# A change to a kernel

A Trainium2 kernel in Tile. Each change is traced through the code before it is run; then its result is given, and at the end why.

## The inputs

From the reference program:

~~~python
D_MODEL = 2048
BATCH = 1
SEQ = 512
DEPTH = 2
CTX_LEN = 256
GRID_W = 64
EPS = 1e-6
NEG = -1e30
N_MOD = 3
A_HEADS = 4
A_DK = 128
A_DV = 128
A_WIDTH = A_HEADS * A_DV
B_HEADS = 4
B_DH = 128
B_WIDTH = B_HEADS * B_DH
C_Q_HEADS = 8
C_KV_HEADS = 2
C_DH = 128
C_WIDTH = C_Q_HEADS * C_DH
MIX_WIDTH = A_WIDTH + B_WIDTH + C_WIDTH
CHUNK = 64
CONV_WIDTH = 3
ATTN_BLOCK = 128
WINDOW = 128
ROPE_BASE = 10000.0
ROPE_AXIS_DIM = C_DH // 2
PROJ_LAYOUT = (
    ('a_q', A_HEADS * A_DK), ('a_f_fwd', A_HEADS * A_DK), ('a_f_bwd', A_HEADS * A_DK),
    ('a_i', A_WIDTH), ('a_gate', A_WIDTH),
    ('b_q', B_WIDTH), ('b_k', B_WIDTH), ('b_v', B_WIDTH), ('b_o', B_WIDTH),
    ('b_gates', 4 * B_HEADS), ('b_z', B_WIDTH),
    ('c_q', C_WIDTH), ('c_k', C_KV_HEADS * C_DH), ('c_v', C_KV_HEADS * C_DH), ('c_z', C_WIDTH),
)
PROJ_WIDTH = 3 * A_HEADS * A_DK + 2 * A_WIDTH + 5 * B_WIDTH + 4 * B_HEADS + 2 * C_WIDTH + 2 * C_KV_HEADS * C_DH
_drawn_inputs = setup_inputs
def setup_inputs(seed: int = 0) -> dict:
    key = jax.random.key(seed)
    ks = jax.random.split(key, 16)
    nrm = jax.random.normal
    x = nrm(ks[0], (BATCH, SEQ, D_MODEL), jnp.float32)
    c = nrm(ks[1], (BATCH, D_MODEL), jnp.float32)
    ctx = nrm(ks[2], (BATCH, CTX_LEN, D_MODEL), jnp.float32)
    c_ctx = nrm(ks[3], (D_MODEL,), jnp.float32)
    w_mod = nrm(ks[4], (DEPTH, D_MODEL, N_MOD * D_MODEL), jnp.float32) * D_MODEL ** -0.5
    b_mod = 0.02 * nrm(ks[5], (DEPTH, N_MOD * D_MODEL), jnp.float32)
    g_pre = 1.0 + 0.05 * nrm(ks[6], (DEPTH, D_MODEL), jnp.float32)
    g_post = 1.0 + 0.05 * nrm(ks[7], (DEPTH, D_MODEL), jnp.float32)
    w_in = nrm(ks[8], (DEPTH, D_MODEL, PROJ_WIDTH), jnp.float32) * D_MODEL ** -0.5
    hgrn_lb_logits = nrm(ks[9], (DEPTH, 2 * A_HEADS * A_DK), jnp.float32)
    mlstm_conv_w = nrm(ks[10], (DEPTH, CONV_WIDTH, 2 * B_WIDTH), jnp.float32) * CONV_WIDTH ** -0.5
    i_bias = 0.1 * nrm(ks[11], (DEPTH, 2, 1, B_HEADS), jnp.float32)
    f_bias = 3.0 + 3.0 * jax.random.uniform(ks[12], (DEPTH, 2, 1, B_HEADS), jnp.float32)
    mlstm_gate_bias = jnp.concatenate([i_bias, f_bias], axis=2).reshape(DEPTH, 4 * B_HEADS)
    attn_sink = nrm(ks[13], (DEPTH, C_Q_HEADS), jnp.float32)
    w_out = nrm(ks[14], (DEPTH, MIX_WIDTH, D_MODEL), jnp.float32) * MIX_WIDTH ** -0.5
    return {'x': x, 'c': c, 'ctx': ctx, 'c_ctx': c_ctx, 'w_mod': w_mod, 'b_mod': b_mod,
            'g_pre': g_pre, 'g_post': g_post, 'w_in': w_in, 'hgrn_lb_logits': hgrn_lb_logits,
            'mlstm_conv_w': mlstm_conv_w, 'mlstm_gate_bias': mlstm_gate_bias,
            'attn_sink': attn_sink, 'w_out': w_out}
def setup_inputs(seed=0):
    import zlib
    import numpy as np
    out = dict(_drawn_inputs(seed))
    spreads = {}
    factors = {'hgrn_lb_logits': 4.815, 'attn_sink': 8.0}
    for name, (base, spread) in spreads.items():
        noise = np.random.default_rng([zlib.crc32(name.encode()), seed]).standard_normal(out[name].shape)
        drawn = base * np.exp(spread * noise) if base else spread * noise
        out[name] = jnp.asarray(drawn.astype(out[name].dtype))
    for name, factor in factors.items():
        out[name] = (out[name] * factor).astype(out[name].dtype)
    return out
~~~

## The kernel

This version passes the check below. Parts that the changes do not touch are left out, as marked.

~~~python
from contextlib import ExitStack, nullcontext
import numpy as np
import concourse.bass as bass
import concourse.tile as tile
from concourse import mybir
F32 = mybir.dt.float32
F32R = mybir.dt.float32r
I32 = mybir.dt.int32
AF = mybir.ActivationFunctionType
ALU = mybir.AluOpType
AX = mybir.AxisListType
P = 128
D = 2048
KT = 16
NL = 512
NC = 256
NT = NL + NC
XW = NL + 2 + NC
CO = NL + 2
DEPTH = 2
EPS = 1e-6
NEG = -1e30
SCALE = float(128.0 ** -0.5)
COLP = [0, 128, 256, 384, CO, CO + 128]
COLN = [0, 128, 256, 384, 512, 640]
FWD = [4, 5, 0, 1, 2, 3]
BWD = [5, 4, 3, 2, 1, 0]
def tile_names():
    names = []
    names.append("bg")
    for h in range(4):
        names += [f"aq{h}", f"af{h}", f"ab{h}", f"ai{h}", f"ag{h}"]
    for h in range(4):
        names += [f"bq{h}", f"bk{h}", f"bv{h}", f"bo{h}", f"bz{h}"]
    names += ["ck0", "ck1", "cv0", "cv1"]
    for h in range(4):
        names += [f"cq{h}", f"cz{h}"]
    names += [f"cq{h}" for h in range(4, 8)] + [f"cz{h}" for h in range(4, 8)]
    return names
NAMES = tile_names()
TIDX = {n: i for i, n in enumerate(NAMES)}
LAST_CTX = {"bg"} | {f"{p}{h}" for p in ("af", "ab", "ai", "bk", "bv") for h in range(4)} | {
    "ck0", "ck1", "cv0", "cv1"}
def emit(tc, I, out, cfg=None, dbg=None):
# ... lines 45 to 49 left out
    V, S, G, T = nc.vector, nc.scalar, nc.gpsimd, nc.tensor
    const = ctx.enter_context(tc.tile_pool(name="const", bufs=1))
    xp = ctx.enter_context(tc.tile_pool(name="xp", bufs=1))
    wp = ctx.enter_context(tc.tile_pool(name="wp", bufs=4))
    psP = ctx.enter_context(tc.tile_pool(name="psP", bufs=2, space=bass.MemoryType.PSUM))
    psW = ctx.enter_context(tc.tile_pool(name="psW", bufs=1, space=bass.MemoryType.PSUM))
    psS = ctx.enter_context(tc.tile_pool(name="psS", bufs=2, space=bass.MemoryType.PSUM))
    def sps(n, name):
        return psS.tile([P, 512], F32, tag="s", name=name)[:, 0:n]
    def dump(name, ap):
        if dbg is not None and name in dbg:
            nc.sync.dma_start(dbg[name], ap)
    def cload(name, shape):
        t = const.tile(shape, F32, name="c_" + name)
        nc.sync.dma_start(t, I[name])
        return t
    cc = cload("cc", [P, KT, 2])
    one = const.tile([P, 1], F32, name="one")
    V.memset(one, 1.0)
    rb = const.tile([P, XW], F32, name="rb")
# ... lines 70 to 74 left out
    C_ = {}
    def early_consts():
        for name, shape in (("sel", [P, 2]), ("bmod", [P, DEPTH, 48]), ("gpre", [P, DEPTH, KT]),
                            ("sel8", [P, 8])):
            C_[name] = cload(name, shape)
    def late_consts():
        for name, shape in (("gpost", [P, DEPTH, KT]), ("ident", [P, P]), ("lbl", [P, DEPTH, 8]),
                            ("convw", [P, DEPTH, 8, 3]), ("gbias", [P, DEPTH]), ("sink", [P, DEPTH, 8]),
                            ("amask", [P, 7, 64]), ("cmask", [P, 2, P])):
            C_[name] = cload(name, shape)
        C_["nsink"] = const.tile([P, DEPTH, 8], F32, name="nsink")
        V.tensor_scalar(out=C_["nsink"], in0=C_["sink"], scalar1=-1.0, scalar2=None, op0=ALU.mult)
    lbt = const.tile([P, 2, 8], F32, name="lbt")
    lb_mx = const.tile([P, 8], F32, name="lb_mx")
    lb_e = const.tile([P, 2, 8], F32, name="lb_e")
# ... lines 90 to 102 left out
    def rsqrt_cols(pool, ss, n, mult, tag):
        r = pool.tile([P, 8], F32, tag=tag + "r", name=tag + "r")[:, 0:n]
        y = pool.tile([P, 8], F32, tag=tag + "y", name=tag + "y")[:, 0:n]
        t = pool.tile([P, 8], F32, tag=tag + "t", name=tag + "t")[:, 0:n]
        V.tensor_scalar(out=r, in0=ss, scalar1=mult, scalar2=EPS, op0=ALU.mult, op1=ALU.add)
        h = pool.tile([P, 8], F32, tag=tag + "h", name=tag + "h")[:, 0:n]
# ... lines 109 to 118 left out
    def token_rstd(pool, acc, n, dst, d0s, tag, later=False):
        ps = sps(n, "ssps")
        for j in range(n):
            T.matmul(ps[:, j:j + 1], acc[:, j * P:j * P + P], one, start=True, stop=True)
        ss = pool.tile([P, 8], F32, tag=tag + "s", name=tag + "s")
        V.tensor_copy(ss[:, 0:n], ps)
        y = rsqrt_cols(pool, ss[:, 0:n], n, 1.0 / D, tag)
        def spread():
            for d0, js in zip(d0s, (range(0, min(n, 4)), range(4, n))):
                if not len(js):
                    continue
                w = sps(len(js) * P, "rbps")
                for i, j in enumerate(js):
                    T.matmul(w[:, i * P:i * P + P], y[:, j:j + 1].to_broadcast([P, P]), C_["ident"],
                             start=True, stop=True)
                V.tensor_copy(dst[:, d0:d0 + len(js) * P], w)
# ... lines 135 to 137 left out
    def stage(src, n=512, pri=False):
        t = wp.tile([P, 512], F32, tag="st", name="st", bufs=7)
        nc.sync.dma_start(t[:, 0:n], src)
        return t
    modt = [const.tile([P, 48, 2], F32, name=f"modt{l}") for l in range(DEPTH)]
    gs = [const.tile([P, KT, 2], F32, name=f"gs{l}") for l in range(DEPTH)]
    gg = [const.tile([P, KT, 2], F32, name=f"gg{l}") for l in range(DEPTH)]
    shh = [const.tile([P, KT, 2], F32R, name=f"shh{l}") for l in range(DEPTH)]
    shl = [const.tile([P, KT, 2], F32R, name=f"shl{l}") for l in range(DEPTH)]
    sc2 = const.tile([P, KT, 2], F32, name="sc2")
    scs = const.tile([P, 512], F32, name="scs")
    mo = const.tile([P, 512], F32, name="mo")
    def emit_mod(l, n, slots=(), between=None):
        ps = sps(512, "modps")
        for kt in range(KT):
            if kt == 8 and between is not None:
                between()
            if kt < len(slots):
# ... lines 156 to 168 left out
    def emit_mods(l, third, g, slots=(), side=True):
        if side or g == 0:
            mods_ps[:] = [sps(512, "modps")]
        ps = mods_ps[0]
        for i in range(2):
            kt = 2 * g + i
            ws = []
            for j in range(4):
# ... lines 177 to 180 left out
                else:
                    ws.append(stage(src))
            prev = None
            for j in (3, 2, 1, 0) if side else range(4):
                with tc.issue_after(prev) if side and prev is not None else nullcontext():
                    prev = T.matmul(ps[32 * j:32 * j + 32, :], scs[:, 32 * kt:32 * kt + 32], ws[j],
                                    start=(i == 0 and (side or g == 0)), stop=(i == 1 and (side or g == 7)),
                                    tile_position=(0, 32 * j)).ins
        if not side and g < 7:
            return
        if g == 0 or not side:
            V.tensor_copy(mo, ps)
        else:
# ... lines 194 to 234 left out
    XP = (NL + 2, NC + 2)
    xs = [[None] * KT, [None] * KT]
    def new_x(kt):
        for o in range(2):
            xs[o][kt] = [xp.tile([P, XP[o]], F32R, tag=f"x{o}{c}{kt}", name=f"x{o}{c}{kt}") for c in "hl"]
    prio = [True]
    def urgent():
        return tc.high_priority() if prio[0] else nullcontext()
    def load_w(src, pool=None, bufs=4):
        with urgent():
            raw = wp.tile([P, 4, P], F32, tag="raw", name="raw", bufs=4)
            nc.sync.dma_start(raw, src)
            hi = (pool or wp).tile([P, 4, P], F32R, tag="hi", name="hi", bufs=bufs)
            lo = (pool or wp).tile([P, 4, P], F32R, tag="lo", name="lo", bufs=bufs)
            S.copy(out=hi, in_=raw)
            V.tensor_tensor(out=lo, in0=raw, in1=hi.bitcast(F32), op=ALU.subtract)
        return hi, lo
    class Proj:
        def __init__(self, src, segs, wide=False, outs=None):
            self.src, self.segs, self.outs, self.lead = src, segs, outs, False
            if outs is not None:
                self.ps = None
            elif wide:
                self.ps = psW.tile([P, 1024], F32, tag="w", name="pp")
            else:
                self.ps = psP.tile([P, 1024], F32, tag="p", name="pp")
        def load(self, q):
            self.w = load_w(self.src[q])
        def mm(self, kt, first, last_):
            for i, (w, j) in enumerate(((0, 0), (0, 1), (1, 0))):
                for k, (o, x0, n, p0) in enumerate(self.segs):
                    dst = self.ps[:, p0:p0 + n] if self.outs is None else self.outs[k][0]
                    T.matmul(dst, self.w[w][:, kt % 4, :], xs[o][kt][j][:, x0:x0 + n],
                             start=(first and i == 0 and (self.outs is None or self.outs[k][1])),
                             stop=(last_ and i == 2 and (self.outs is None or self.outs[k][2])))
    def run_proj(projs, before=None, order=(0, 1, 2, 3), then=None, by_kt=True):
        for q in order:
            if before is not None:
                before(q)
            for p in projs:
                p.load(q)
            if then is not None:
                then(q)
            kts = range(4 * q, 4 * q + 4)
            for kt, p in [(kt, p) for kt in kts for p in projs] if by_kt else [(kt, p) for p in projs for kt in kts]:
                p.mm(kt, kt == 4 * order[0], kt == 4 * order[3] + 3)
    SEG_C = ((1, 0, NC + 2, NL),)
    SEG_L = ((0, 0, NL, 0),)
    SEG_ALL = SEG_L + SEG_C
    SEG_EARLY = SEG_L + ((1, 2, NC, CO),)
    SEG_LAT = ((0, 0, 256, 256), (0, 256, 258, 512))
    PACE = ({"c": 0.7, "a": 0.2, "b": 1.2}, {"c": 0.3, "a": 0, "b": 0.5})
    LAST = (2, 3, 0, 1)
    DIRECT = 7
    def split_part(o, kt, d0, n, src, scale=None):
        h, lo = (x[:, d0:d0 + n] for x in xs[o][kt])
        if scale is None:
            a = S.copy(out=h, in_=src)
            v = V.tensor_tensor(out=lo, in0=src, in1=h.bitcast(F32), op=ALU.subtract)
        else:
            a = S.activation(out=h, in_=src, func=AF.Copy, scale=scale)
            v = V.scalar_tensor_tensor(out=lo, in0=src, scalar=scale, in1=h.bitcast(F32),
                                       op0=ALU.mult, op1=ALU.subtract)
        return a.ins, v.ins
    def put_shift(l, kt, o):
        d0 = (NL, 0)[o]
        for x, sh in zip(xs[o][kt], (shh, shl)):
            V.tensor_copy(x[:, d0:d0 + 2], sh[l][:, kt, :].bitcast(F32))
    EARLY = ["ck0", "cv0", "cq0", "cz0", "cq1", "cz1"]
    def emit_start(U, E_, Z, PAIR, small, make_early):
# ... lines 305 to 308 left out
        sg = const.tile([P, KT, 2], F32, name="sgc")
# ... lines 310 to 314 left out
        def third(i, j):
            if j == 0:
                two[i] = PAIR(i, "mw").rearrange("p a b -> p (a b)")
            return two[i][:, 512 * j:512 * j + 512]
        def spare(q):
            x0 = [lambda t=f"x0{c}{k}": xp.tile([P, XP[0]], F32, tag=t, name="mw")[:, 0:512]
                  for k in range(4 + 4 * q, KT) for c in "hl"]
            one_ = [lambda: U(10, "mw")[:, 0:512]] + [lambda: Z("mw")[:, 0:512] for _ in range(2)]
            pairs = [lambda i=i, j=j: third(i, j) for i in range(3) for j in range(3)]
            return (one_ + pairs, x0, x0 + one_, pairs)[q]
        parts = list(range(8))
        lv = []
        def half(j):
            if j == 0:
                lv.append(small("lvc", 1280, 1))
            return lv[0][:, 512 * j:512 * j + 512]
        more = [lambda i=i, j=j: third(i, j) for i in range(3) for j in range(3)] + [
            lambda j=j: half(j) for j in range(2)]
        def shift_part(q):
            if parts:
                g = parts.pop(0)
                emit_mods(0, 0, g, more[8 * g:8 * g + 8], side=False)
        def part(q):
            emit_mod(0, 4 + q, slots=spare(q), between=early_consts if q == 0 else None)
            if q == 2:
                late_consts()
        def inputs(q):
            for kt in range(4 * q, 4 * q + 4):
                new_x(kt)
                x = U((5, 7, 8)[kt % 4], "xs") if kt % 4 < 3 else small("lvc", 1280, 1)
                nc.sync.dma_start(x[:, 0:NT], I["xin"][kt])
                for o, (s0, d0, n) in enumerate(((0, 0, NL), (NL, 2, NC))):
# ... lines 347 to 358 left out
        pa, pb = (psP.tile([P, 1024], F32, tag="p", name="pp") for _ in range(2))
        pw = psW.tile([P, 1024], F32, tag="w", name="pp")
# ... lines 361 to 364 left out
        ps = [Proj(I["win"][0, TIDX[nm]], SEG_EARLY, outs=o) for nm, o in zip(EARLY, outs)]
        prio[0] = False
        part(0)
        run_proj(ps, then=inputs)
        early_dst = make_early()
        for i, nm in enumerate(EARLY):
            if i < 4:
                src = [o[0] for o in outs[i]]
            else:
                p = Proj(I["win"][0, TIDX[nm]], SEG_EARLY)
                run_proj([p], shift_part)
                src = [p.ps[:, 0:NL], p.ps[:, CO:XW]]
            with tc.high_priority():
                for c0, x in zip((0, CO), src):
                    n = x.shape[1]
                    V.tensor_tensor(out=early_dst[nm][:, c0:c0 + n], in0=x, in1=rb[:, c0:c0 + n], op=ALU.mult)
        prio[0] = True
        for kt in range(KT):
            put_shift(0, kt, 1)
        V.tensor_copy(shs[:, 0:512].rearrange("p (k w) -> p k w", w=32)[:, :, 0:2], modt[0][:, 0:KT, :])
        for names in (EARLY[0:4], EARLY[4:]):
            n = len(names)
            w = psW.tile([P, 1024], F32, tag="w", name="shps")
            ps = [w[:, 0:P], w[:, 512:512 + P]] + [sps(P, "shps") for _ in range(n - 2)]
            so = wp.tile([P, 512], F32, tag="st", name="so", bufs=7)
# ... lines 390 to 403 left out
    def run_units(l, last, up, mods):
# ... lines 405 to 408 left out
        def U(i, name):
            return up.tile([P, 776], F32, tag=f"u{i}", name=name)
        def PAIR(i, name):
            return up.tile([P, 2, 776], F32, tag=f"p{i}", name=name)
        def Z(name):
            return up.tile([P, 776], F32, tag="z", name=name, bufs=2)
        def E_(name):
            return up.tile([P, 776], F32, tag="e", name=name, bufs=2)
        def small(tag, n, bufs=2):
            return up.tile([P, n], F32, tag=tag, name=tag, bufs=bufs)
        def is_lat(nm):
            return last and nm not in LAST_CTX
        def proj(nm):
            if nm in early:
# ... lines 423 to 425 left out
            p = Proj(I["win"][l, TIDX[nm]], SEG_LAT if is_lat(nm) else SEG_ALL)
            if l == 0 and gate:
                emit_mods(0, 2, gate.pop(0))
            pace = PACE[l].get(nm[0], 0) if nm != "bg" else 0
            def mod_step(q):
                calls[0] += 0 if gate else pace
                while calls[0] >= 1 and mods and not gate:
                    calls[0] -= 1
                    add_mod(*mods.pop(0))
            run_proj([p], mod_step, order=LAST if nm == "bz3" else (0, 1, 2, 3))
            return p
        def evac(nm, p, dst, extra=None, bias=True):
            with tc.high_priority():
                return evac_(nm, p, dst, extra, bias)
        def biases(nm, z):
            return [(slice(c0, c0 + n), z[:, NL + j:NL + j + 1])
                    for j, (c0, n) in enumerate(((0, NL), (CO, NC))) if j == 0 or not is_lat(nm)]
        def evac_(nm, p, dst, extra, bias):
            if nm in early:
# ... lines 445 to 452 left out
            for cs, b in biases(nm, dst) if bias else ():
                if extra is None:
                    V.tensor_scalar(out=dst[:, cs], in0=dst[:, cs], scalar1=b, scalar2=None, op0=ALU.add)
                else:
# ... lines 457 to 459 left out
        def silu_bias(nm, z):
            e = E_("sg")
            for cs, b in biases(nm, z):
                S.activation(out=e[:, cs], in_=z[:, cs], func=AF.Sigmoid, bias=b)
                V.scalar_tensor_tensor(out=z[:, cs], in0=z[:, cs], scalar=b, in1=e[:, cs],
                                       op0=ALU.add, op1=ALU.mult)
        def width(nm):
            return NL if is_lat(nm) else XW
        def silu_inplace(z, w, mul=None):
            e = E_("sg")
            S.activation(out=e[:, 0:w], in_=z[:, 0:w], func=AF.Sigmoid)
            if mul is None:
                V.tensor_tensor(out=z[:, 0:w], in0=z[:, 0:w], in1=e[:, 0:w], op=ALU.mult)
            else:
                V.scalar_tensor_tensor(out=z[:, 0:w], in0=z[:, 0:w], scalar=mul, in1=e[:, 0:w],
                                       op0=ALU.mult, op1=ALU.mult)
        def to_tokens(src, dst, chunks, width_=P):
            two = isinstance(dst, list) and len(dst) == 2
            dst = dst if isinstance(dst, list) else [dst]
            for i, g in enumerate((chunks[0:4], chunks[4:6])):
                if not g:
                    continue
                t, c0 = (dst[i], g[0]) if two else (dst[0], 0)
                d = t[:, 0:(g[-1] + 1 - c0) * width_].rearrange("p (c w) -> p c w", w=width_)
                ps = sps(len(g) * P, "tps")
                for j, c in enumerate(g):
                    T.transpose(ps[:, j * P:j * P + P], src[:, COLP[c]:COLP[c] + P], C_["ident"])
                S.copy(out=d[:, g[0] - c0:g[0] - c0 + len(g), 0:P], in_=ps.rearrange("p (c w) -> p c w", w=P))
        ALLC = [0, 1, 2, 3, 4, 5]
        OUTC = [0, 1, 2, 3] if last else ALLC
        nout = len(OUTC)
        def to_mixed(tok, gate, kt):
            w = psW.tile([P, 1024], F32, tag="w", name="mixps")
# ... lines 493 to 495 left out
            V.tensor_tensor(out=m[:, 0:NL], in0=w[:, 0:NL], in1=gate[:, 0:NL], op=ALU.mult)
            if not last:
                V.tensor_tensor(out=m[:, NL:NT], in0=w[:, NL:NT], in1=gate[:, CO:XW], op=ALU.mult)
            n = nout * P
            if kt == DIRECT:
                for o, d0, s0, n_ in ((1, 2, NL, NC), (0, 0, 0, NL)):
                    if o == 0 or not last:
                        tail[:] = split_part(o, kt, d0, n_, m[:, s0:s0 + n_])
            if kt != DIRECT or dbg is not None:
                nc.sync.dma_start(mixd[l][kt][:, 0:n], m[:, 0:n])
        def token_norm(tok):
            ss = small("ss", 8)
            for c in OUTC:
                j_ = small("sqj", P, 1)
                S.activation(out=j_, in_=tok[:, c * P:c * P + P], func=AF.Square,
                             accum_out=ss[:, c:c + 1])
            rs = rsqrt_cols(up, ss[:, 0:nout], nout, 1.0 / 128.0, "tn")
            t3 = tok[:, 0:nout * P].rearrange("p (c w) -> p c w", w=P)
            V.tensor_tensor(out=t3, in0=t3, in1=rs.unsqueeze(2).to_broadcast([P, nout, P]), op=ALU.mult)
        gT = up.tile([P, 2, 6, 4, 4], F32, name="gT")
        crb = up.tile([P, 48], F32, name="crb")
        def b_gates():
            p = proj("bg")
            z = evac("bg", p, Z("zg"), extra=C_["gbias"][:, l:l + 1])
            L = E_("Lg")
# ... lines 521 to 524 left out
            F_, M_ = U(8, "Fg"), U(9, "Mg")
# ... lines 526 to 529 left out
                    def rd(t, a):
                        x = t[a:a + 32, s0:s0 + n]
                        return x[:, ::-1] if rev else x
# ... lines 533 to 549 left out
            A_, B_ = U(11, "Ag"), Z("Bg")
            WI, WS = E_("WI"), E_("WS")
# ... lines 552 to 555 left out
            NB = U(5, "NB")
            PK = [U(7, "PF"), U(8, "PB")]
            for d, (r0, rev) in enumerate(((0, False), (64, True))):
                for s0, d0, n in ((0, NL, NC), (NC, 0, NL)):
                    def rd(t):
                        x = t[r0:r0 + 32, s0:s0 + n]
                        return x[:, ::-1] if rev else x
# ... lines 563 to 578 left out
        def mixed(t, c0, n, b, two=776):
            ap = [tuple(t.ap[0]), (2 * b, n // (2 * b)), (b + two, 2), (1, b)]
            ap = ap[0:1] + [x for x in ap[1:] if x[1] > 1]
            return bass.AP(tensor=t.tensor, offset=t.offset + c0, ap=ap)
        def blocks(t, c0, b, o0, o1, one_=False):
            ap = [tuple(t.ap[0]), (2 * b, 128 // b), (o1 - o0, 2), (0 if one_ else 1, b)]
            return bass.AP(tensor=t.tensor, offset=t.offset + c0 + o0, ap=ap)
        def unit_a(h):
# ... lines 587 to 607 left out
            AT = U(7, "AT")
# ... lines 609 to 613 left out
            for gi, (c0, chunks) in enumerate(((CO, (4, 5)), (0, (0, 1)), (256, (2, 3)))):
                sc = chunks[0] in OUTC
                g = slice(c0, c0 + 256)
                if sc:
# ... lines 618 to 620 left out
                    lv = psW.tile([P, 1024], F32, tag="w", name="lv")
                    scores = []
                    def score(prev, slot, km, qm, swap=0):
                        for i in range(2):
                            for c in range(2):
                                o = i * 512 + slot * 64
                                t0, t1 = i * P + 64 * c, i * P + 64 * (c ^ swap)
                                with tc.issue_after(prev) if prev is not None else nullcontext():
                                    prev = T.matmul(lv[64 * c:64 * c + 64, o:o + 64], km[:, t0:t0 + 64],
                                                    qm[:, t1:t1 + 64], start=True, stop=True,
                                                    tile_position=(0, 64 * c)).ins
                        return prev
                    score(None, 6, km, qm)
                    V.tensor_tensor(out=Q2[:, ::-1, g], in0=q[:, g].unsqueeze(1).to_broadcast([P, 2, 256]),
# ... lines 635 to 651 left out
                if sc:
                    prev = None
                    for x in scores[::-1]:
                        prev = score(prev, *x)
                    for i, c in enumerate(chunks):
                        tm = small("tm", 448, 1)
# ... lines 658 to 696 left out
            w = psW.tile([P, 1024], F32, tag="w", name="aops")
            prev = None
            for c in OUTC:
                ps, cs = w[:, c * P:c * P + P], slice(COLP[c], COLP[c] + P)
                prods = [(Q_[:, cs], St[d][order[d].index(c)]) for d, Q_ in enumerate((Qf, Qb))]
                prods = [x for x in prods if x[1] is not None] + [(AT[:, c * P:c * P + P], vt[:, c * P:c * P + P])]
                with tc.issue_after(prev) if prev is not None else nullcontext():
                    for i, (a_, b_) in enumerate(prods):
                        prev = T.matmul(ps, a_, b_, start=(i == 0), stop=(i == len(prods) - 1)).ins
            for c0 in (0, 512):
                if c0 < nout * P:
# ... lines 708 to 711 left out
        def conv(z, dst, nm, i):
            segs = ((0, NL),) if is_lat(nm) else ((0, NL), (CO, NC))
            w = width(nm)
            V.tensor_scalar(out=dst[:, 0:w], in0=z[:, 0:w], scalar1=C_["convw"][:, l, i, 1:2], scalar2=None,
                            op0=ALU.mult)
            for s, n in segs:
                V.scalar_tensor_tensor(out=dst[:, s + 1:s + n], in0=z[:, s:s + n - 1],
                                       scalar=C_["convw"][:, l, i, 0:1], in1=dst[:, s + 1:s + n],
                                       op0=ALU.mult, op1=ALU.add)
                V.scalar_tensor_tensor(out=dst[:, s:s + n - 1], in0=z[:, s + 1:s + n],
                                       scalar=C_["convw"][:, l, i, 2:3], in1=dst[:, s:s + n - 1],
                                       op0=ALU.mult, op1=ALU.add)
        def unit_b(h):
            bb = []
            QK = PAIR(0, "bqk")
            KB = PAIR(1, "bkb")
# ... lines 728 to 737 left out
            WT = [U(8, "WTf"), U(9, "WTb")]
            w = psW.tile([P, 1024], F32, tag="w", name="stps")
# ... lines 740 to 753 left out
            KW = bb
# ... lines 755 to 758 left out
            VO = PAIR(2, "bvo")
# ... lines 760 to 820 left out
            for g in (OUTC[0:4], OUTC[4:6]):
                if not g:
                    continue
                n = len(g) * P
# ... lines 825 to 834 left out
        def rope(z, cosT, sinT):
            t = E_("rope")
            V.tensor_tensor(out=t[0:64, 0:NL], in0=z[64:P, 0:NL], in1=sinT[64:P], op=ALU.mult)
            V.tensor_tensor(out=t[64:P, 0:NL], in0=z[0:64, 0:NL], in1=sinT[0:64], op=ALU.mult)
            V.tensor_tensor(out=z[:, 0:NL], in0=z[:, 0:NL], in1=cosT, op=ALU.mult)
            V.tensor_tensor(out=z[:, 0:NL], in0=z[:, 0:NL], in1=t[:, 0:NL], op=ALU.add)
        def halves(z, i, name, w):
            t = up.tile([P, 2, 776], F32R, tag=f"p{i}", name=name)
            S.copy(out=t[:, 0, 0:w], in_=z[:, 0:w])
            V.tensor_tensor(out=t[:, 1, 0:w], in0=z[:, 0:w], in1=t[:, 0, 0:w].bitcast(F32), op=ALU.subtract)
            return t
        def every(t, c0, step, n, w=P):
            return bass.AP(tensor=t.tensor, offset=t.offset + c0, ap=[tuple(t.ap[0]), (step, n), (1, w)])
        def attend(h, cs, q, kr, vt, m):
            n_ = len(cs)
            ps = psW.tile([P, 1024], F32, tag="w", name="scps")
# ... lines 851 to 865 left out
            mx, bi, su, si = (sm[:, 2 * i:2 * i + n_] for i in range(4))
            if n_ == 2 and ns[0] == ns[1]:
                V.tensor_reduce(out=mx, in_=ps.rearrange("p (c k) -> p c k", c=2), axis=AX.X, op=ALU.max)
            else:
# ... lines 870 to 900 left out
        def unit_c():
            CS = PAIR(1, "cs")
# ... lines 903 to 905 left out
            def values(g):
                nm = f"cv{g}"
                z = evac(nm, proj(nm), None if nm in early else U(5, "zcv"))
                if g == 0 or not last:
                    ts = [small("lvc", 1280, 1)[:, 0:NT]]
                else:
                    ts = [wp.tile([P, 512], F32, tag="st", name="cvt", bufs=7)[:, 0:n] for n in (NL, NC)]
                to_tokens(z, ts, ALLC)
                return [t[:, c:c + P] for t in ts for c in range(0, t.shape[1], P)]
            vts = []
            for h in range(8):
                g = h // 4
                if h % 4 == 0:
                    nm = f"ck{g}"
                    z = evac(nm, proj(nm), None if nm in early else U(7, "zck"))
                    rope(z, cosT, sinT)
                    kr = halves(z, 0, "ckr", XW)
                    vt = vts.pop(0) if vts else values(g)
                    if f"cv1" in ready:
                        vts.append(values(1))
                nm, zn = f"cq{h}", f"cz{h}"
                q = evac(nm, proj(nm), None if nm in early else U((7, 5)[h % 2], "cq"))
                rope(q, cosT, sinT)
                q = halves(q, 2, "cqr", width(nm))
                m = evac(zn, proj(zn), None if zn in early else U(10 + h % 2, "cz"), bias=False)
                silu_bias(zn, m)
                for cs in ((0, 3), (1,), (2,)) if last else ((0, 3), (1, 4), (2, 5)):
                    attend(h, cs, q, kr, vt, m)
                nc.sync.dma_start(mixd[l][8 + h][:, 0:NL], m[:, 0:NL])
                if not last:
                    nc.sync.dma_start(mixd[l][8 + h][:, NL:NT], m[:, CO:XW])
        if l == 0:
            def make_early():
                early.update({"ck0": Z("zck"), "cv0": Z("zcv"), "cq0": U(7, "cq"), "cz0": U(10, "cz"),
                              "cq1": U(5, "cq"), "cz1": U(11, "cz")})
                return early
            emit_start(U, E_, Z, PAIR, small, make_early)
            emit_lb()
        unit_c()
        b_gates()
        for h in range(4):
            unit_a(h)
        for h in range(4):
            unit_b(h)
        while gate:
            emit_mods(0, 2, gate.pop(0))
        while mods:
            add_mod(*mods.pop(0))
    ready = {}
    tail = []
    def project_mid(l, pp):
        passes = ((1, 2, NL, NC, 1), (0, 0, 0, 256, 0), (0, 256, 256, 256, 0))
        order = LAST
        def load_pass(i):
            o, d0, s0, n, v = passes[i]
            for q in order:
                for kt in range(4 * q, 4 * q + 4):
                    if kt != DIRECT:
                        split_part(o, kt, d0, n, stage(mixd[l][kt][:, s0:s0 + n], n)[:, 0:n])
        load_pass(0)
        with tc.issue_after(tail[0]), tc.issue_after(tail[1]):
            for i in range(1, len(passes)):
                load_pass(i)
        def sums(n, tag):
            acc = pp.tile([P, n], F32, tag=tag, name=tag, bufs=2 + (tag == "accn"))
            def add(src, first):
                if first:
                    S.activation(out=acc, in_=src, func=AF.Square)
                else:
                    sq = pp.tile([P, n], F32, tag="sq" + tag, name="sq", bufs=2)
                    S.activation(out=sq, in_=src, func=AF.Square)
                    return V.tensor_tensor(out=acc, in0=acc, in1=sq, op=ALU.add)
            return acc, add
        def project(i, hook=None):
            o, d0, s0, n, v = passes[i]
            acc, add = sums(n, "acc")
            ys = []
            for g in ([[0, 1, 2, 3]] if i == 0 else []) + [[j] for j in range(4 * (i == 0), KT)]:
                seg = ((o, d0, n, 0),)
                if len(g) > 1:
                    ps = [psP.tile([P, 1024], F32, tag="p", name="pp") for _ in range(2)]
                    pr = [Proj(I["wout"][l, j], seg, outs=((ps[j // 2][:, 512 * (j % 2):512 * (j % 2) + n],
                                                            True, True),)) for j in g]
                else:
                    pr = [Proj(I["wout"][l, j], seg, wide=(i == 0 and g[0] == 4)) for j in g]
                run_proj(pr, order=order, by_kt=False)
                for j, p in zip(g, pr):
                    res = p.ps[:, 0:n] if p.outs is None else p.outs[0][0]
                    y = pp.tile([P, n], F32, tag=f"y{i % 2}_{j}", name=f"y{i % 2}_{j}")
                    with tc.high_priority():
                        S.activation(out=y, in_=res, func=AF.Copy, scale=gg[l][:, j, v:v + 1])
                        done = add(res, j == 0)
                    ys.append(y)
                if hook is not None:
                    with tc.issue_after(done.ins) if done is not None else nullcontext():
                        hook(g[-1])
            return ys, acc
        def norm(i, acc):
            n = passes[i][3]
            rby = pp.tile([P, n], F32, tag="rby", name="rby", bufs=2)
            return rby, token_rstd(const, acc, n // P, rby, (0, 0), "rs", True)
        def residual(i, kt, y, rby, add=None):
            o, d0, s0, n, v = passes[i]
            V.tensor_tensor(out=y, in0=y, in1=rby, op=ALU.mult)
            xr = pp.tile([P, n], F32, tag="xr", name="xr", bufs=12)
            nc.sync.dma_start(xr, I["xin"][kt][:, s0:s0 + n])
            V.tensor_tensor(out=y, in0=y, in1=xr, op=ALU.add)
            split_part(o, kt, d0, n, y, gs[l + 1][:, kt, v:v + 1])
            if i != 1:
                put_shift(l + 1, kt, o)
            add(y, kt == 0)
            if v == 0:
                nc.sync.dma_start(x1d[kt][:, s0:s0 + n], y)
        nxt = [None] * len(passes)
        def finish(i, ys, acc):
            nxt[i], add = sums(256, "accn")
            st = {}
            def step(j):
                if "kt" not in st:
                    st["rby"], st["spread"] = norm(i, acc)
                    st["kt"] = 0
                else:
                    if st["kt"] == 0:
                        st["spread"]()
                    for _ in range(2 if j < KT - 1 else KT):
                        if st["kt"] < KT:
                            residual(i, st["kt"], ys[st["kt"]], st["rby"], add)
                            st["kt"] += 1
            return step
        hook = None
        for i in range(len(passes)):
            hook = finish(i, *project(i, hook))
        for i in range(2):
            token_rstd(const, nxt[i], 2, rb, ((CO, 0)[i], 0), "rs")
        hook(0)
        seg = [(o, d0, n, p0) for (o, d0, s0, n, v), p0 in zip(passes, (NL, 0, 256))]
        seg[0] = (1, 0, NC + 2, NL)
        lead = [(nm, Proj(I["win"][l + 1, TIDX[nm]], seg[0:2], wide=(i == 2)))
                for i, nm in enumerate(("ck0", "cv0", "cv1"))]
        for i, (_, p) in enumerate(lead):
            run_proj([p])
            p.segs, p.lead = seg[2:3], i < 2
            if i == 0:
                hook(KT - 1)
        with tc.high_priority():
            sp = token_rstd(const, nxt[2], 2, rb, (256, 0), "rs", True)
        for i, (_, p) in enumerate(lead):
            run_proj([p])
            if i == 0:
                sp()
        ready.update(lead)
    def project_last(l, pp):
        kts = [kt for q in LAST for kt in range(4 * q, 4 * q + 4)]
        for kt in kts:
            if kt != DIRECT:
                split_part(0, kt, 0, NL, stage(mixd[l][kt][:, 0:NL]))
        gps = sps(P, "ggps")
        T.transpose(gps[0:KT, :], gg[l][:, :, 0], C_["ident"])
        grow = pp.tile([KT, P], F32, name="grow")
        S.copy(out=grow, in_=gps[0:KT, :])
        nc.sync.dma_start(ggd, grow)
        ggr = pp.tile([P, D], F32, name="ggr")
        nc.sync.dma_start(ggr, ggd.rearrange("a b -> (a b)").unsqueeze(0).to_broadcast([P, D]))
        x1t = {}
        def residual_tokens(kt):
            src = [stage(x1d[kt + b]) for b in range(2)]
            for half in range(2):
                ps = sps(512, "xtps")
                for i in range(2):
                    for b in range(2):
                        c = 2 * half + i
                        T.transpose(ps[:, (2 * i + b) * P:(2 * i + b + 1) * P], src[b][:, c * P:c * P + P], C_["ident"])
                for i in range(2):
                    t = xp.tile([P, XP[1]], F32, tag=f"x1{'hl'[i]}{kt + half}", name="x1t")[:, 0:256]
                    S.copy(out=t, in_=ps[:, 256 * i:256 * i + 256])
                    x1t[2 * half + i, kt // 2] = t
        ys = [pp.tile([P, D], F32, name=f"yt{c}") for c in range(4)]
        ssq = [pp.tile([P, 4], F32, name=f"ssq{c}") for c in range(4)]
        unit = [0]
        def banks(cs, end):
            out_ = []
            if end:
                out_ = [p.tile([P, 1024], F32, tag=t, name="pp")[:, 0:512] for p, t in ((psW, "w"), (psP, "p"))]
                return dict(zip(cs, out_))
            for a in range(0, len(cs), 2):
                wide = unit[0] % 3 == 2
                unit[0] += 1
                t = (psW if wide else psP).tile([P, 1024], F32, tag="w" if wide else "p", name="pp")
                out_ += [t[:, 0:512], t[:, 512:1024]]
            return dict(zip(cs, out_))
        def finish(c):
            ss = pp.tile([P, 1], F32, tag="ssum", name="ssum", bufs=2)
            V.tensor_reduce(out=ss, in_=ssq[c], axis=AX.X, op=ALU.add)
            rs = rsqrt_cols(pp, ss, 1, 1.0 / D, f"rs{c}")
            for g in range(4):
                for a in range(2):
                    y = ys[c][:, 512 * g + 256 * a:512 * g + 256 * a + 256]
                    V.scalar_tensor_tensor(out=y, in0=y, scalar=rs, in1=x1t[c, 2 * g + a], op0=ALU.mult, op1=ALU.add)
                nc.sync.dma_start(out[c * P:c * P + P, 512 * g:512 * g + 512], ys[c][:, 512 * g:512 * g + 512])
        n = [0]
        for g in range(4):
            for cs in ((0, 1), (2, 3)) if g == 3 else ((0, 1, 2, 3),):
                ps = banks(cs, g == 3 and cs[0] == 2)
                def mm(c, kt, w):
                    for i, (a, b) in enumerate(((0, 0), (0, 1), (1, 0))):
                        T.matmul(ps[c], xs[0][kt][a][:, c * P:c * P + P], w[b].rearrange("p a b -> p (a b)"),
                                 start=(kt == kts[0] and i == 0), stop=(kt == kts[-1] and i == 2))
                def evac(c):
                    with tc.high_priority():
                        sq = pp.tile([P, 512], F32, tag="sqj", name="sqj")
                        S.activation(out=sq, in_=ps[c], func=AF.Square, accum_out=ssq[c][:, g:g + 1])
                        V.tensor_tensor(out=ys[c][:, 512 * g:512 * g + 512], in0=ps[c],
                                        in1=ggr[:, 512 * g:512 * g + 512], op=ALU.mult)
                    if g == 3:
                        finish(c)
                rest = []
                for k, kt in enumerate(kts):
                    src = I["wlast"][g, kt].rearrange("p (a b) -> p a b", a=4)
                    w = load_w(src, *((pp, 3) if n[0] % 2 and (g or k >= 8) else ()))
                    n[0] += 1
                    if k < (9 if g == 3 and cs[0] == 2 else 12):
                        for c in cs:
                            mm(c, kt, w)
                    else:
                        rest.append((kt, w))
                for c in cs:
                    for kt, w in rest:
                        mm(c, kt, w)
                    if g == 3 and c >= 2:
                        evac(c)
                for c in cs:
                    if not (g == 3 and c >= 2):
                        evac(c)
                if g < 2:
                    for kt in range(8 * g, 8 * g + 8, 2):
                        residual_tokens(kt)
    for l in range(layers):
        last = l == DEPTH - 1
        mods = [(i, 4 * third + j, kt) for i, third in (((1, 0), (1, 1)), ((1, 2),))[l]
                for j in range(4) for kt in range(KT)]
        with tc.tile_pool(name=f"unit{l}", bufs=1, reuse_waits="tile") as up:
            run_units(l, last, up, mods)
        with tc.tile_pool(name=f"post{l}", bufs=1, reuse_waits="tile") as pp:
            (project_last if last else project_mid)(l, pp)
    ctx.close()
def rope_tables():
    t = np.arange(NL)
    inv = (np.float32(10000.0) ** (-np.arange(0, 64, 2, dtype=np.float32) / np.float32(64))).astype(np.float32)
    row = (t // 64).astype(np.float32)[:, None] * inv[None]
    col = (t % 64).astype(np.float32)[:, None] * inv[None]
    ang = np.concatenate([row, col], axis=1).astype(np.float32).T
    cos, sin = np.cos(ang).astype(np.float32), np.sin(ang).astype(np.float32)
    return (np.ascontiguousarray(np.concatenate([cos, cos], 0)),
            np.ascontiguousarray(np.concatenate([sin, -sin], 0)))
def a_masks():
    s = np.arange(P)[:, None] % 64
    t = np.arange(64)[None, :]
    out = np.zeros((P, 7, 64), np.float32)
    for i, b in enumerate((32, 16, 8, 4, 2, 1)):
        out[:, i] = (s // (2 * b) == t // (2 * b)) & (s // b != t // b)
    out[:, 6] = s == t
    return out
def c_masks():
    q = np.arange(P)[:, None]
    k = np.arange(P)[None, :]
    return np.ascontiguousarray(np.stack(
        [np.where(k >= q, 0.0, NEG), np.where(k <= q, 0.0, NEG)], axis=1).astype(np.float32))
ROPE_PERM = np.concatenate([np.arange(0, 32), np.arange(64, 96), np.arange(32, 64), np.arange(96, 128)])
def win_columns():
    o = {}
    start = 0
    for n, w in (("aq", 512), ("af", 512), ("ab", 512), ("ai", 512), ("ag", 512), ("bq", 512),
                 ("bk", 512), ("bv", 512), ("bo", 512), ("bg", 16), ("bz", 512), ("cq", 1024),
                 ("ck", 256), ("cv", 256), ("cz", 1024)):
        o[n] = start
        start += w
    cols = []
    for nm in NAMES:
        if nm == "bg":
            c = -np.ones(P, np.int64)
            for quad, first in ((0, 0), (1, 4), (2, 8), (3, 12)):
                c[32 * quad:32 * quad + 4] = o["bg"] + first + np.arange(4)
        else:
            c = o[nm[:2]] + P * int(nm[2:]) + np.arange(P)
            if nm[:2] in ("cq", "ck"):
                c = c[ROPE_PERM]
        cols.append(c)
    return np.stack(cols)
def host_arrays(x, c, ctx, c_ctx, w_mod, b_mod, g_pre, g_post, w_in, hgrn_lb_logits, mlstm_conv_w,
                mlstm_gate_bias, attn_sink, w_out):
    f = lambda a: np.ascontiguousarray(np.asarray(a))
    a = {}
    xt, ct = np.asarray(x)[0].T, np.asarray(ctx)[0].T
    a["xin"] = f(np.concatenate([xt, ct], axis=1).reshape(KT, P, NT))
    cc = np.stack([np.asarray(c)[0], np.asarray(c_ctx)], axis=1)
    a["cc"] = f(cc.reshape(KT, P, 2).transpose(1, 0, 2))
    wm = np.asarray(w_mod).reshape(DEPTH, KT, P, 12, 512)
    a["wmod"] = f(wm.transpose(0, 3, 1, 2, 4))
    a["bmod"] = f(np.asarray(b_mod).reshape(DEPTH, 48, P).transpose(2, 0, 1))
    a["gpre"] = f(np.asarray(g_pre).reshape(DEPTH, KT, P).transpose(2, 0, 1))
    a["gpost"] = f(np.asarray(g_post).reshape(DEPTH, KT, P).transpose(2, 0, 1))
    cols = win_columns()
    nt = len(NAMES)
    wi = np.asarray(w_in)
    w = np.zeros((DEPTH, nt, KT, P, P), wi.dtype)
    wr = wi.reshape(DEPTH, KT, P, wi.shape[2])
    for i in range(nt):
        ok = cols[i] >= 0
        w[:, i][..., ok] = wr[..., cols[i][ok]]
    a["win"] = np.ascontiguousarray(w.reshape(DEPTH, nt, 4, 4, P, P).transpose(0, 1, 2, 4, 3, 5))
    wo = np.asarray(w_out).reshape(DEPTH, 4, 4, P, KT, P)
    a["wout"] = f(wo[:DEPTH - 1].transpose(0, 4, 1, 3, 2, 5))
    a["wlast"] = f(np.asarray(w_out)[DEPTH - 1].reshape(KT, P, 4, 512).transpose(2, 0, 1, 3))
    a["lbl"] = f(np.asarray(hgrn_lb_logits).reshape(DEPTH, 8, P).transpose(2, 0, 1))
    cw = np.asarray(mlstm_conv_w).reshape(DEPTH, 3, 8, P)
    a["convw"] = f(cw.transpose(3, 0, 2, 1))
    gb = np.asarray(mlstm_gate_bias)
    g = np.zeros((P, DEPTH), gb.dtype)
    for quad in range(4):
        g[32 * quad:32 * quad + 4] = gb[:, 4 * quad:4 * quad + 4].T
    a["gbias"] = g
    a["sink"] = f(np.broadcast_to(np.asarray(attn_sink)[None], (P, DEPTH, 8)))
    sel = np.zeros((P, 2), np.float32)
    for j in range(4):
        sel[32 * j, 0] = sel[32 * j + 1, 1] = 1.0
    a["sel"] = sel
    sel8 = np.zeros((P, 8), np.float32)
    for j in range(8):
        sel8[32 * (j // 2) + j % 2, j] = 1.0
    a["sel8"] = sel8
    a["ident"] = np.eye(P, dtype=np.float32)
    a["amask"] = a_masks()
    a["cmask"] = c_masks()
    a["cosT"], a["sinT"] = rope_tables()
    return a
def kernel(**inputs):
    import concourse.bacc as bacc
    from concourse.bass_utils import run_bass_kernel_spmd
    arrays = host_arrays(**inputs)
    nc = bacc.Bacc("TRN2", target_bir_lowering=False, num_devices=1)
    I = {k: nc.dram_tensor(f"in_{k}", v.shape, mybir.dt.from_np(v.dtype), kind="ExternalInput").ap()
         for k, v in arrays.items()}
    out = nc.dram_tensor("out_0", (NL, D), F32, kind="ExternalOutput").ap()
    with tile.TileContext(nc, schedule_with_timeline_sim=True) as tc:
        emit(tc, I, out)
    r = run_bass_kernel_spmd(nc, [{f"in_{k}": v for k, v in arrays.items()}], core_ids=[0])
    y = r.results[0]["out_0"]
    return np.ascontiguousarray(y)[None]
~~~

## The check

Each version is built for the chip and then run in the instruction-level simulator with its race detector on. The run must end, and the outputs must be finite and agree with the reference within bounds. A version can fail by a data race, a semaphore race, a deadlock, NaN or inf, wrong values, a read of memory that it has not written, or a refusal by the build. The simulator fills memory that was never written with NaN and refuses most reads of bytes that still belong to an earlier tile. Tile gives a tile its slot at its first write; tiles of one tag take their slots in the order in which the code first writes them, while other ready work may be reordered; a deadlock over slots is found when the kernel is built.

## Change 1, to the kernel above

~~~diff
--- before.py
+++ after.py
@@ -1108,8 +1108,9 @@
                 ps = banks(cs, g == 3 and cs[0] == 2)
                 def mm(c, kt, w):
                     for i, (a, b) in enumerate(((0, 0), (0, 1), (1, 0))):
-                        T.matmul(ps[c], xs[0][kt][a][:, c * P:c * P + P], w[b].rearrange("p a b -> p (a b)"),
+                        x = T.matmul(ps[c], xs[0][kt][a][:, c * P:c * P + P], w[b].rearrange("p a b -> p (a b)"),
                                  start=(kt == kts[0] and i == 0), stop=(kt == kts[-1] and i == 2))
+                    return x.ins
                 def evac(c):
                     with tc.high_priority():
                         sq = pp.tile([P, 512], F32, tag="sqj", name="sqj")
@@ -1128,9 +1129,12 @@
                             mm(c, kt, w)
                     else:
                         rest.append((kt, w))
+                prev = None
                 for c in cs:
                     for kt, w in rest:
-                        mm(c, kt, w)
+                        with tc.issue_after(prev) if prev is not None and g == 3 else nullcontext():
+                            end = mm(c, kt, w)
+                    prev = end
                     if g == 3 and c >= 2:
                         evac(c)
                 for c in cs:
~~~

### Trace

1. The diff, in order.
   - Hunk 1, `mm(c, kt, w)` in `project_last`: each matmul result is bound to `x`, and the function returns `x.ins` of the third matmul. Operands, flags and the target `ps[c]` are unchanged.
   - Hunk 2, the rest loop: `prev = None` before `for c in cs`. The calls of `mm` run inside `tc.issue_after(prev)` when `prev` is set and `g == 3`, else inside `nullcontext()`. `end` takes the last result and `prev = end` follows each `c`.
   - No tile, tag, bank, shape or index changes. The only new thing is a set of NoSync edges between TensorE instructions.

2. Is `.ins` available on a matmul result, and is the name `x` safe? `emit_mods` has `tile_position=(0, 32 * j)).ins` and then `tc.issue_after(prev)`, so the type fits. `x` is local to `mm`, which reads no outer `x`. `return x.ins` sits after the `for i` loop of three, so `x` is always bound. The early call `mm(c, kt, w)` under `if k < ...` drops the value.

3. Is `end` always bound when `prev = end` runs, and which `end` is it? `banks(cs, end)` has a parameter of that name, local to itself. In the g loop `end` is a new local of `project_last`, and no nested function reads it. For g = 0..2 the limit is 12 of 16 kts, so `rest` holds 4 entries. For g = 3, cs = (0, 1) the limit is 12 again, 4 entries. For cs = (2, 3) it is 9, 7 entries. `rest` is never empty, so `end` is bound in the first inner trip.

4. Which edges arise? For g = 0..2 the condition on `g == 3` gives `nullcontext()` throughout.
   - g = 3, cs = (0, 1): c = 0 has `prev` None, 12 matmuls free. Then `prev` is the last matmul of c = 0, and c = 1's 12 matmuls each get an edge to it.
   - cs = (2, 3): `prev` is reset to None; c = 2 issues 7 × 3 = 21 matmuls free, then c = 3's 21 get an edge to the last of c = 2.
   - All edges point from a later-traced instruction to an earlier one on the same engine.

5. Could such an edge close a cycle over slots? c = 3 now waits in issue order for all of c = 2, which needs all seven `rest` weights loaded. Those need slots of `hi` and `lo`. Pool choice is `(pp, 3) if n[0] % 2 and (g or k >= 8)`, else `wp` with 4. At cs = (2, 3), n begins at 16 × 4 = 64, so k parity is n parity. `rest` has k = 9..15: odd 9, 11, 13, 15 in `pp`, even 10, 12, 14 in `wp`. Four pairs are wanted from three `pp` slots.

6. Does k = 15 need a slot that only c = 3 can release? `pp` takes k = 1, 3, 5, 7, 9, 11, 13, 15. With three slots, k = 15 reuses the slot of k = 9. k = 9 belongs to `rest` because the test is `k < 9`. Its readers are c = 2's `mm` at k = 9 and c = 3's `mm` at k = 9. The k = 9 tile is released only after c = 3's matmuls on it. The last matmul of c = 2 is on k = 15, whose `hi` and `lo` want that slot.

7. Is the code's own order already blocking, so that this count is misread? Without edges, c = 3's k = 9 matmuls depend on the weights of k = 9, on the `xs` tiles and on bank `ps[3]`, and the scheduler may issue them ahead of c = 2's k = 15. That is how four pairs fit three slots before the change: tile instructions are reordered when ready. With the edge, c = 3's k = 9 must follow c = 2's k = 15. The chain is: `hi` of k = 15 waits for the release of k = 9; that release waits for c = 3's k = 9; that waits for c = 2's k = 15; that waits for `hi` of k = 15. It is a closed cycle.

8. Does any slot escape it? The tag is `hi` in `pp`, `bufs=3` passed through `load_w(src, pool, bufs)`; `lo` likewise. `wp` holds 10, 12, 14 in four slots, no trouble. Nothing else in `pp` supplies the tag.
   - The pair (0, 1): `rest` k = 12..15; n starts at 48, so `pp` takes 13 and 15 and `wp` takes 12 and 14. These fit, so the edge there is harmless.

9. Other places: the edge adds no memory access, and the banks for cs = (2, 3) come from `psW` and `psP` in separate tiles. `evac(2)` reads `ps[2]` after its stop matmul, as before, in a bank apart from `ps[3]`. No data race arises from the change.

10. Forecast: the new edges make all of c = 3's tail follow c = 2's k = 15, while k = 15 needs the slot that c = 3's k = 9 holds. The cycle holds on every schedule, and a deadlock over slots is found when the kernel is built. A deadlock is expected first.

Verdict before the run: it deadlocks (chance of passing: 4 in 100).

### Result

The version deadlocked.

~~~text
DeadlockException: Deadlock detected!
Tile hi_30800 (needed by I-30802, InstTensorCopy from kernel.py::249) is waiting for a slot of tag 'hi' (without tag= or offset=, a tile's tag is its name) of pool 'post1' (bufs=3); all of that tag's slots are held by hi_30764, hi_30776, hi_30788.
If the tiles on a line above must be live at the same time, raise bufs= for their tag or give some of them another tag.
  line 1253, in kernel: with tile.TileContext(nc, schedule_with_timeline_sim=True) as tc:
~~~

## Trying a fix

Step 7 found it: `hi_30800` is k = 15, and `hi_30764`, `hi_30776`, `hi_30788` are k = 9, 11, 13 in `post1`. A repair that keeps each edge of the change must give k = 15 a slot free of c = 3's tail; `wp`, with only 10, 12, 14 of four, has one without more memory.

~~~diff
--- before.py
+++ after.py
@@ -1123,5 +1123,5 @@
                 for k, kt in enumerate(kts):
                     src = I["wlast"][g, kt].rearrange("p (a b) -> p a b", a=4)
-                    w = load_w(src, *((pp, 3) if n[0] % 2 and (g or k >= 8) else ()))
+                    w = load_w(src, *((pp, 3) if n[0] % 2 and n[0] < 79 and (g or k >= 8) else ()))
                     n[0] += 1
                     if k < (9 if g == 3 and cs[0] == 2 else 12):
~~~

At the last load `n[0]` is 64 + 15 = 79, so only k = 15 moves to `wp`. There it follows k = 14 and takes the slot of k = 8, which is read before the tail and carries no new edge. The tail then holds 9, 11, 13 in three slots and 10, 12, 14, 15 in four, for `hi` and `lo` alike. No load follows and no space is added. The remaining risk is a fault that the failed build hid. Chance of passing: 93 in 100.

The patched version passed the check.

The run confirms that the build now ends and the outputs agree, in the simulator and not on a chip. The patch cures the fault and keeps each edge of the change. It gives up the strict even and odd alternation between `wp` and `pp` for the last load, and the literal 79 ties it to the present loop counts. The pair `cs = (0, 1)` needs no mending.

## Why change 1 failed

The deciding rule is that a slot comes back only after the last reader of its tile. An ordering edge may therefore not put that reader behind an instruction that needs a tile still waiting for the slot. The slot count comes from `(pp, 3)` and `bufs`, and the edge from `tc.issue_after(prev)`.

Before the change no edge held c = 3 back, so it could read the oldest tail tile and free it before c = 2 reached the last one.

On a chip. The build stops while the instructions are being ordered, so no program exists and nothing reaches a chip.

The trace in hindsight. The forecast was right, and steps 5 to 7 decided it. The run bears out step 6's count of slots and step 7's cycle. The patched version keeps the edges of both pairs and passes, so the edges alone were not the fault; together with a fourth shared tile in three slots they were. Its pass, with the edge on the pair (0, 1) kept, also agrees with step 8.

To carry over. When an ordering edge makes one consumer's reads follow another's last read, count the tiles both share per tag and pool: if they exceed `bufs`, the late load waits on a reader that waits on it.
